# A change to a kernel

A Trainium2 kernel in Tile. Each change is traced through the code before it is run; then its result is given, and at the end why.

## The inputs

From the reference program:

~~~python
D_MODEL = 1024
BATCH = 1
SEQ = 128
DEPTH = 2
DEC_BATCH = 1
DEC_SEQ = 1024
PAST_LEN = 128
GRID_W = 64
HEAD_DIM = 64
ROPE_BASE = 10000.0
N_EVEN = (DEPTH + 1) // 2
N_ODD = DEPTH // 2
MIX_WIDTH = D_MODEL
A_HEADS = D_MODEL // 128
A_KV_HEADS = A_HEADS // 4
A_GROUP = A_HEADS // A_KV_HEADS
A_WIDTH = A_HEADS * HEAD_DIM
A_KV_WIDTH = A_KV_HEADS * HEAD_DIM
WINDOW = 128
BLOCK = 128
B_HEADS = D_MODEL // 128
B_WIDTH = B_HEADS * HEAD_DIM
DECAY_LORA = 64
AAA_LORA = 64
B_SHIFT_WIDTH = 3 * B_WIDTH + DECAY_LORA + AAA_LORA
C_HEADS = D_MODEL // 128
C_QK_DIM = 64
C_V_DIM = 2 * C_QK_DIM
C_WIDTH = C_HEADS * C_V_DIM
EVEN_IN = A_WIDTH + 2 * A_KV_WIDTH + A_WIDTH + B_SHIFT_WIDTH + B_WIDTH
ODD_IN = 2 * (C_HEADS * 2 * C_QK_DIM) + C_WIDTH + C_WIDTH
NORM_EPS = 1e-6
RWKV_LN_EPS = 64e-5
SUBLN_EPS = 1e-5
NEG_INF = -1e30
kernel_name = "hybrid_diffusion_prefix_step"
F32 = jnp.float32
~~~

The reference program's inputs, by name, type and shape:

~~~text
x_prompt: float32 [1, 128, 1024]
x_sample: float32 [1, 1024, 1024]
cache_a_k: float32 [1, 1, 128, 2, 64]
cache_a_v: float32 [1, 1, 128, 2, 64]
state_rwkv: float32 [1, 1, 2, 8, 64, 64]
cache_c_k: float32 [1, 1, 128, 8, 128]
cache_c_v: float32 [1, 1, 128, 8, 128]
c: float32 [1, 1024]
c_ctx: float32 [1024]
ada_w: float32 [2, 1024, 3072]
ada_b: float32 [2, 3072]
norm_pre: float32 [2, 1024]
norm_post: float32 [2, 1024]
w_out: float32 [2, 1024, 1024]
even_w_in: float32 [1, 1024, 3456]
a_sink: float32 [1, 8]
b_mu: float32 [1, 1664]
b_w0: float32 [1, 2, 512]
b_w2: float32 [1, 2, 64, 512]
b_a0: float32 [1, 2, 512]
b_a2: float32 [1, 2, 64, 512]
b_kk: float32 [1, 512]
b_ka: float32 [1, 512]
b_rk: float32 [1, 512]
b_ln_w: float32 [1, 512]
b_ln_b: float32 [1, 512]
odd_w_in: float32 [1, 1024, 4096]
c_lq1: float32 [1, 64]
c_lk1: float32 [1, 64]
c_lq2: float32 [1, 64]
c_lk2: float32 [1, 64]
c_subln: float32 [1, 128]
~~~

## The kernel

This version passes the check below. Parts that the changes do not touch are left out, as marked.

~~~python
import math
from contextlib import ExitStack
import numpy as np
import concourse.bass as bass
import concourse.tile as tile
from concourse import mybir
from concourse._compat import with_exitstack
F32 = mybir.dt.float32
F32R = mybir.dt.float32r
I32 = mybir.dt.int32
AF = mybir.ActivationFunctionType
ALU = mybir.AluOpType
AX = mybir.AxisListType
PSUM = bass.MemoryType.PSUM
DRAM = bass.MemoryType.DRAM
P = 128
D = 1024
KT = D // P
NT = 9
TOK = NT * P
THIRD = 384
# ... lines 22 to 33 left out
def rope_tables():
# ... lines 35 to 37 left out
    row = (t // 64).astype(np.float32)[:, None] * inv[None]
# ... lines 39 to 120 left out
def hybrid_step(ctx: ExitStack, tc: tile.TileContext, I, O, stop=99):
    nc = tc.nc
    PE, VE, AE, GE, SP = nc.tensor, nc.vector, nc.scalar, nc.gpsimd, nc.sync
# ... lines 124 to 128 left out
    def space(name, bufs, **kw):
        return tc.tile_pool(name=name, bufs=bufs, reuse_waits="tile", **kw)
    uid = [0]
    def tl(pool, shape, tag, dt=F32, bufs=None):
        uid[0] += 1
        kw = {} if bufs is None else {"bufs": bufs}
        return pool.tile(list(shape), dt, tag=tag, name=f"{tag}_{uid[0]}", **kw)
    cp = ctx.enter_context(space("cp", 1))
    dp = ctx.enter_context(tc.tile_pool(name="dp", bufs=1, space=DRAM))
# ... lines 138 to 148 left out
    def load_cst(pool, *names):
        a, b = CST[names[0]][0], sum(CST[names[-1]])
        c = tl(pool, [P, b - a], f"cst{names[0]}", bufs=1)
        SP.dma_start(c, I["cst"][:, a:b])
        return [c[:, CST[n][0] - a:sum(CST[n]) - a] for n in names]
    rope_view = lambda c: c.rearrange("p (s t d) -> p s t d", s=2, t=8)
    def zipped(a, na, b, nb):
        x = y = 0
        while a is not None or b is not None:
            if b is None or (a is not None and x * nb <= y * na):
                x += 1
                if next(a, 0) == 0:
                    a = None
                    continue
            else:
                y += 1
                if next(b, 0) == 0:
                    b = None
                    continue
            yield
    def after(*works):
# ... lines 170 to 175 stand in the diff
    def some(work, n):
        for _ in range(n):
            if work is not None and next(work, 0) == 0:
                return
            yield
    def silu2(pool, x, out, tag="sge"):
        e = tl(pool, [P, x.shape[1]], tag, bufs=2)
        AE.activation(e, x, AF.Tanh, scale=0.5)
        VE.scalar_tensor_tensor(out, e, 1.0, x, op0=ALU.add, op1=ALU.mult)
    def rsqrt(pool, v):
        n = v.shape[1]
        y, t = tl(pool, [P, n], f"rsy{n}", bufs=2), tl(pool, [P, n], f"rst{n}", bufs=2)
        VE.tensor_scalar(t.bitcast(I32), v.bitcast(I32), 1, None, op0=ALU.logical_shift_right)
        VE.tensor_scalar(y.bitcast(I32), t.bitcast(I32), -1, 0x5F3759DF, op0=ALU.mult, op1=ALU.add)
        for _ in range(3):
            VE.tensor_tensor(t, y, y, ALU.mult)
            VE.scalar_tensor_tensor(t, t, -0.5, v, op0=ALU.mult, op1=ALU.mult)
            VE.scalar_tensor_tensor(y, t, 1.5, y, op0=ALU.add, op1=ALU.mult)
        return y
    def load_split(src, hi, lo, n, raw_pool, step=1024):
        for j in range(0, n, step):
# ... lines 197 to 199 left out
            AE.copy(hi[:, j:j + w], raw[:, :w])
            GE.tensor_tensor(lo[:, j:j + w], raw[:, :w], hi[:, j:j + w].bitcast(F32), ALU.subtract)
    sc = tl(cp, [P, 16], "sc")
    cin = pc("c", 0, 16)
    silu2(cp, cin, sc)
    VE.tensor_scalar(sc, sc, 0.5, None, op0=ALU.mult)
    gs = [tl(cp, [P, KT, 2], f"gs{l}") for l in range(2)]
    sh = [tl(cp, [P, KT, 2], f"sh{l}") for l in range(2)]
    gate = [tl(dp, [2, D], f"gate{l}") for l in range(2)]
    for l in range(2):
# ... lines 210 to 222 stand in the diff
            ps = tl(psum, [P, 512], tag)[:, 0:2]
            PE.transpose(ps, row, ident[:2, :2])
            m, j = (c + i) // 8, (c + i) % 8
            b = pc("adab", 24 * l + c + i)
            if m == 0:
                VE.tensor_scalar(sh[l][:, j], ps, b, None, op0=ALU.add)
            elif m == 1:
                VE.tensor_scalar(gs[l][:, j], ps, b, pc("npre", 8 * l + j), op0=ALU.add, op1=ALU.mult)
            else:
                VE.tensor_scalar(gcol[:, l, :, j], ps, b, pc("npost", 8 * l + j), op0=ALU.add, op1=ALU.mult)
            yield
    def mod_gate(l, psum, tag, rows):
        pt = tl(psum, [P, 512], tag)
        PE.transpose(pt[:16, :P], gcol[:, l].rearrange("p r c -> p (r c)"), ident)
        row = rows()[:16, :P]
        VE.tensor_copy(row, pt[:16, :P])
        SP.dma_start(gate[l].rearrange("r (c n) -> (r c) n", n=P), row)
    def sumsq(junk, x, out):
        AE.activation(junk, x, AF.Square, accum_out=out)
    def prenorm_third(l, i, xs, pool, psum, hh, hl):
        ss = tl(pool, [P, 3], "ss")
        for j, x in enumerate(xs):
            sumsq(tl(pool, [P, D], "junk"), x, ss[:, j:j + 1])
        VE.tensor_scalar(ss, ss, 1.0 / D, EPS, op0=ALU.mult, op1=ALU.add)
        rs = rsqrt(pool, ss)
        xn = []
        for j, x in enumerate(xs):
# ... lines 250 to 271 left out
        for _ in proj_steps(*args):
            pass
    def proj_T(psum, hh, hl, wh, wl, tag="ps"):
# ... lines 275 to 282 left out
    def weights(pool, src, n, tag, raw_pool, step=1024, bufs=None):
        hi, lo = (tl(pool, [P, KT, n], tag + e, F32R, bufs) for e in "hl")
        load_split(src.rearrange("p k n -> p (k n)"), hi.rearrange("p k n -> p (k n)"),
                   lo.rearrange("p k n -> p (k n)"), KT * n, raw_pool, step)
        return hi, lo
    def rope_apply(pool, rope, ps, n, t, outs):
# ... lines 289 to 292 left out
        if t is None:
            for i, out in enumerate(outs):
                AE.copy(out, twice(ps, i))
# ... lines 296 to 306 left out
        for i, out in enumerate(outs):
            GE.tensor_tensor(out, twice(a, i), twice(b, i), ALU.add)
    yT0 = tl(dp, [D, TOK], "yT0")
    yT1 = tl(dp, [D, TOK], "yT1")
# ... lines 311 to 316 stand in the diff
    VE.tensor_scalar(nsink, sink, -1.0, None, op0=ALU.mult)
    def dup(ap):
        return ap.rearrange("p (o d) -> p o d", o=1).to_broadcast([ap.shape[0], 2, ap.shape[1]])
    def stack_split(dst, src):
        AE.copy(dst, src)
        VE.tensor_tensor(dst[64:], src[64:], dst[64:].bitcast(F32), ALU.subtract)
    def dup_split(hi, lo, src):
        h2, l2 = (v.rearrange("p (o d) -> p o d", o=2) for v in (hi, lo))
        AE.copy(h2, dup(src))
        VE.tensor_tensor(l2, dup(src), h2.bitcast(F32), ALU.subtract)
    def gate_T(pool, psum, hh, hl, wh, wl, out):
# ... lines 328 to 333 stand in the diff
        GE.memset(pad[:, P + 1:P + 3], 0.0)
        for j, ps in proj_T(psum, hh, hl, *w):
            a = P if j == 0 else 0
            if a:
                AE.copy(pad[:, 1:P + 1], ps[:, :P])
            AE.copy(pad[:, THIRD * j + a + 3:THIRD * j + THIRD + 3], ps[:, a:THIRD])
            yield
        n = TOK + 2
        s, m = tl(pool, [P, n], "bs", bufs=1), tl(pool, [P, n], "bm", bufs=1)
        GE.tensor_tensor(s, pad[:, 0:n], pad[:, 2:n + 2], ALU.add)
        AE.activation(m, pad[:, 1:n + 1], AF.Copy, scale=mu2[:, 0, i:i + 1])
        VE.scalar_tensor_tensor(m, s, mu2[:, 1, i:i + 1], m, op0=ALU.mult, op1=ALU.add)
# ... lines 346 to 351 stand in the diff
        AE.activation(s, m, AF.Square, scale=pc("kk", i - 4))
        at = lambda t: slice(P * t + 2 * (t > 0), P * t + 2 * (t > 0) + P)
        yb = tl(pool, [P, 2 * NT, 64], "yb", bufs=1)
        def norms():
            pss = tl(p_tr, [P, 512], "pt")
            for t in range(NT):
                PE.matmul(pss[:, 2 * t:2 * t + 2], s[:, at(t)], ind, start=True, stop=True)
# ... lines 359 to 362 left out
            AE.copy(yb, y.rearrange("p (n o) -> p n o", o=1).to_broadcast([P, 2 * NT, 64]))
# ... lines 364 to 367 left out
        def scale3(t0):
# ... lines 369 to 372 left out
            for lo, hi in ((0, 1), (1, 3)) if t0 == 0 else ((0, 3),):
                c = slice(at(t0 + lo).start, at(t0 + hi - 1).stop)
                VE.scalar_tensor_tensor(m[:, c], m[:, c], pc("kk", i - 4), pt[:, P * lo:P * hi], op0=ALU.mult,
                                        op1=ALU.mult)
        later += [None, norms, scale]
    def transposed(blocks, wp, rp, pool, psum, p_tr, hh, hl, ind):
# ... lines 379 to 385 stand in the diff
                work = b_block(i, now, later, pool, psum, p_tr, hh, hl, ind)
            else:
                o = tl(pool, [P, TOK + 4], "bo")[:, :TOK]
                work = gate_T(pool, psum, hh, hl, *now, o)
            for _ in work:
                yield
                f = later.pop(0) if later else None
                if f:
                    f()
            if kind != "b":
                SP.dma_start(gaT[P * i:P * i + P] if kind == "a" else pbT[P * (13 + i):P * (14 + i)], o)
        for f in later:
# ... lines 398 to 400 left out
    def a_group(g, hh, hl, wp, rp, ap, psum, rope, idb, msk):
        p_pr, p_tr, p_s, p_o = psum
        wh, wl = weights(wp, I["wa"][g], THIRD, "wa", rp, bufs=1)
        kst = tl(ap, [P, TOK], "kst", F32R)
        vh, vl = tl(ap, [P, NT, P], "vh", F32R), tl(ap, [P, NT, P], "vl", F32R)
        kr, vr = tl(ap, [P, P], "kr"), tl(ap, [P, 64], "vr")
        SP.dma_start(kr, I["akT"][g])
        SP.dma_start(vr, I["av"][:, g])
        stack_split(kst[:, 0:P], kr)
# ... lines 410 to 435 left out
        def near(t):
            if t == 0:
                return [(0, kp)], [(vph, vpl)], []
            lo, hi = max(1, t - 1), min(8, t + 1)
# ... lines 440 to 470 left out
        def values(t):
            kv = near(t)[1]
            pr = [prs.pop((t, hp)) for hp in range(2)]
# ... lines 474 to 477 left out
            def parts(j):
# ... lines 479 to 496 left out
            for e in range(2):
                s = slice(64 * e, 64 * e + 64)
# ... lines 499 to 501 left out
        for k in range(NT + 2):
# ... lines 503 to 505 left out
            if 2 <= k:
                yield from values(k - 2)
# ... lines 508 to 515 left out
    VE.tensor_scalar(mu2[:, 0], pc("mu", 0, 13), -1.0, 1.0, op0=ALU.mult, op1=ALU.add)
    VE.tensor_scalar(mu2[:, 1], pc("mu", 0, 13), 0.5, None, op0=ALU.mult)
    with ExitStack() as ph1:
        hp = ph1.enter_context(space("hT0", 1))
        hh, hl = tl(hp, [P, KT, TOK], "hh", F32R), tl(hp, [P, KT, TOK], "hl", F32R)
        with ExitStack() as su:
# ... lines 522 to 528 stand in the diff
                for t in range(3 * i, 3 * i + 3):
                    x = tl(xp, [P, D], "x", bufs=4)
                    SP.dma_start(x, I["x"][P * t:P * t + P])
                    xs.append(x)
                prenorm_third(0, i, xs, xp, ps, hh, hl)
        wp = ph1.enter_context(space("wp", 2))
        rp = ph1.enter_context(space("rp", 2))
        ap = ph1.enter_context(space("ap", 1))
        bp = ph1.enter_context(space("bp", 2))
        psum = [ph1.enter_context(space(n, b, space=PSUM))
                for n, b in (("ppr", 2), ("ptr", 3), ("psc", 1), ("ppo", 1))]
        left, right, rope = load_cst(bp, "left", "right", "rope")
        ind, = load_cst(rp, "ones")
        ind = ind[:, 0:P:64]
# ... lines 543 to 546 left out
        for i, n in enumerate((left, right)):
            VE.tensor_copy(msk[i], n)
        def mixer_a():
            for g in range(2):
                yield from a_group(g, hh, hl, wp, rp, ap, psum, rope, idb, msk)
        blocks = [("a", 0), ("a", 1)] + [("b", i) for i in (4, 0, 5, 1, 6)] + [("a", 2), ("a", 3)] + [
            ("b", i) for i in (7, 2, 3, 12, 8, 9, 10, 11)] + [("g", i) for i in range(4)]
        rest = transposed(blocks, wp, rp, bp, psum[0], psum[1], hh, hl, ind)
        run(some(rest, 7), 1, None, 1)
# ... lines 556 to 560 left out
    class Out:
# ... lines 562 to 564 left out
        def load(s, n):
            k0 = len(s.w)
            p = s.pools.enter_context(space(f"ow{s.l}{k0}", 1, side="right"))
            for k in range(k0, k0 + n):
                hi, lo = tl(p, [P, D], f"wo{k}h", F32R), tl(p, [P, D], f"wo{k}l", F32R)
# ... lines 570 to 577 left out
    def out_tile(out, t, yT, res, pool, banks):
        yh, yl = tl(pool, [P, KT, P], "yh", F32R), tl(pool, [P, KT, P], "yl", F32R)
        y, x = tl(pool, [P, KT, P], "yt", bufs=2 - out.l), tl(pool, [P, D], "xr", bufs=1)
        SP.dma_start(y, yT[:, P * t:P * t + P].rearrange("(k p) n -> p k n", p=P))
        SP.dma_start(x, res)
        AE.copy(yh, y)
        VE.tensor_tensor(yl, y, yh.bitcast(F32), ALU.subtract)
# ... lines 585 to 587 left out
        for j in range(2):
            w = slice(512 * j, 512 * j + 512)
            for k, (wh, wl) in enumerate(out.w):
                PE.matmul(pss[j], yh[:, k], wh[:, w], start=k == 0, stop=False)
                PE.matmul(pss[j], yh[:, k], wl[:, w], start=False, stop=False)
                PE.matmul(pss[j], yl[:, k], wh[:, w], start=False, stop=k == KT - 1)
# ... lines 594 to 598 left out
        VE.tensor_tensor(v, ss[:, 0:1], ss[:, 1:2], ALU.add)
        VE.tensor_scalar(v, v, 1.0 / D, EPS, op0=ALU.mult, op1=ALU.add)
        rs = rsqrt(pool, v)
        for j in range(2):
            c = slice(512 * j, 512 * j + 512)
            VE.scalar_tensor_tensor(o[:, c], pss[j], rs[:, 0:1], out.gate[0 if t == 0 else 1][:, c], op0=ALU.mult,
                                    op1=ALU.mult)
# ... lines 606 to 612 stand in the diff
    VE.tensor_scalar(kac[:, 0], pc("ka", 0, 4), 0.5, None, op0=ALU.mult)
    VE.tensor_scalar(kac[:, 1], pc("ka", 0, 4), -0.5, 1.0, op0=ALU.mult, op1=ALU.add)
    rkh = tl(cp, [P, 4], "rkh")
    VE.tensor_scalar(rkh, pc("rk", 0, 4), 0.5, None, op0=ALU.mult)
    class Item:
        def __init__(s, pairs, start, first=True, last=True):
            s.pairs, s.start, s.first, s.last = pairs, start, first, last
            s.nl = len(pairs)
            s.steps = 8 // s.nl
        def lanes(s, d):
            w = 512 // s.nl
            for i, p in enumerate(s.pairs):
                yield p, slice(w * i, w * i + w), slice(s.start[d], s.start[d] + w)
        def chunks(s, x, d, scan=False):
            v = x.rearrange("p (x a t) -> p x a t", a=2, t=64)
            if d == 0 or scan:
                return v
            return v[:, ::-1, ::-1, ::-1] if s.nl == 1 else v[:, :, ::-1, ::-1]
        def tile_at(s, x, d):
            return 3 - x if d and s.nl == 1 else x
    half_of = lambda j: slice(64 * j, 64 * j + 64)
    low, high = (lambda j: slice(64 * j, 64 * j + 32)), (lambda j: slice(64 * j + 32, 64 * j + 64))
    four = lambda x: x.rearrange("p (x a t) -> p x a t", a=2, t=64)
# ... lines 636 to 642 stand in the diff
            x = hb(pool, [P, 512])
            for p, c, tok in it.lanes(d):
                SP.dma_start(x[:, c], pbT[P * blk(p):P * blk(p) + P, tok])
# ... lines 646 to 656 stand in the diff
            else:
                for i, p in enumerate(it.pairs):
# ... lines 659 to 666 stand in the diff
        EI = hb(pool, [P, 8, 65])
        VE.memset(EI[:, :, 0:1], 1.0)
        AE.activation(EI[:, :, 1:65], G.rearrange("p (n t) -> p n t", t=64), AF.Exp, scale=-C1)
        AE.activation(G, G, AF.Exp, scale=C1)
        AE.copy(it.D[:, d], EI[:, :, 64])
# ... lines 672 to 676 left out
        kbt = tl(pre, [P, 4, 4, 64], "kbt", bufs=2)
        bt, kt = kbt[:, :, 1:3], kbt[:, :, 0:4:3]
        VE.scalar_tensor_tensor(bt, four(ta), 1.0, order(nkk), op0=ALU.add, op1=ALU.mult)
        VE.tensor_tensor(bt, bt, four(G), ALU.mult)
        yield
        for i, p in enumerate(it.pairs):
            c = slice(512 // it.nl * i, 512 // it.nl * (i + 1))
            AE.activation(ta[:, c], ta[:, c], AF.Identity, scale=kac[:, 0, p:p + 1], bias=kac[:, 1, p:p + 1])
        ke = hb(pool, [P, 512])
        VE.tensor_tensor(four(ke), order(k), four(ta), ALU.mult)
        yield
        VE.tensor_tensor(kt, four(ke), four(G), ALU.mult)
        if d:
            vs = hb(pool, [P, 512])
            AE.copy(four(vs), order(v))
            v = vs
        it.front[d] = r, v, ke, kbt
        yield
    def b_front(it, d, pool, pre, ps_y, ps_a, vmask):
        r, v, ke, kbt = it.front[d]
        if d == 0:
            it.q, it.kb = {}, {}
# ... lines 699 to 722 stand in the diff
                pn = tl(ps_y, [P, 4, P], "py")
                for i, src in enumerate((kbt[:, x, 0:2].rearrange("p a t -> p (a t)"),
                                         kbt[:, x, 2:4].rearrange("p a t -> p (a t)"), v[:, P * x:P * x + P],
                                         zr[:, x, 0].rearrange("p a t -> p (a t)"))):
                    PE.transpose(pn[:, i], src, ident)
                AE.copy(it.kb[d][:, 2 * x:2 * x + 2], pn[:, 0:2])
                AE.copy(it.VU[:, x, d], pn[:, 2:3].to_broadcast([P, 2, P]))
                AE.copy(it.zn[:, d, x], pn[:, 3])
                yield
            pa = tl(ps_a, [P, 2, 2, 2, 2, 64], "pa")
            for x in (x0, x0 + 1):
                for a in range(2):
                    for h in range(2):
                        s = half_of(h)
# ... lines 737 to 744 left out
            it.tail = VE.tensor_tensor(it.q[d][:, 2 * x0:2 * x0 + 4].rearrange("p c h t -> p h c t"),
                             pa.rearrange("p h x a z t -> p h (x a) z t")[:, :, :, 1], mk(1, 4), ALU.mult)
            yield
            pv = tl(ps_y, [P, 2, 2, 64], "py")
            for x in (x0, x0 + 1):
                for h in range(2):
                    for a in range(2):
                        PE.matmul(pv[half_of(1 - a), x - x0, h], it.za[half_of(a), a, d, x, h],
                                  it.VU[half_of(a), x, d, a, half_of(h)], start=True, stop=True)
            AE.copy(it.av[:, d, x0:x0 + 2], pv.rearrange("p x h v -> p x (h v)"))
# ... lines 755 to 757 left out
    def b_subst(it, pre, eye):
        mp, rpb = tl(pre, [P, 32, 32], "mp"), tl(pre, [P, 16, 32], "rp")
        tmp = tl(pre, [P, 136], "tmp")
        za = units(it)
        SP.dma_start(rpb.rearrange("p t i -> p (t i)"), eye)
        for g in range(4):
            s = slice(32 * g, 32 * g + 32)
# ... lines 765 to 768 left out
        for j in range(31, 0, -1):
            t = j // 2
            n = 16 - t
            tv = tmp[:, :n * j].rearrange("p (t i) -> p t i", i=j)
# ... lines 773 to 780 stand in the diff
        for g in (0, 2, 1, 3):
# ... lines 782 to 788 stand in the diff
        yield
        pv = tl(ps_s, [P, 16, 32], "sc")
        for u in range(16):
            for e in range(2):
                PE.matmul(pv[high(e), u], za[1 - e][low(e), u, 32:64], rt11[low(e), u], start=True, stop=True)
        for e in range(2):
            AE.copy(v1[high(e)], pv[high(e)])
        yield
        pv = tl(ps_s, [P, 16, 32], "sc")
        for u in range(16):
            for e in range(2):
                PE.matmul(pv[low(e), u], v1[high(e), u], Rt[high(e), u, 32:64], start=True, stop=True)
        for e in range(2):
            AE.copy(Rt[low(e), :, 32:64], pv[low(e)])
        yield
        De = tl(pre, [P, 2, 8], "De")
# ... lines 805 to 818 stand in the diff
                             pe[:, e].rearrange("p d x t -> p (d x) t"),
                             De[:, :, 1 - e:8:2].rearrange("p d (x o) -> p (d x) o", o=1).to_broadcast([P, 8, 64]),
                             ALU.mult)
        yield
        for d in range(2):
            pt = tl(ps_s, [P, 4, 2, 64], "sc")
            for x in range(4):
                for h in range(2):
                    for e in range(2):
                        PE.matmul(pt[half_of(e), x, h], Rt[half_of(e), 8 * d + 2 * x + h],
                                  it.av[half_of(e), d, x, half_of(h)], start=True, stop=True)
            for e in range(2):
                AE.copy(it.VU[half_of(e), :, d, 1 - e], pt[half_of(e)].rearrange("p x h v -> p x (h v)"))
            yield
    def b_scan(it, lanes, H0, ring, ps_s, ps_y):
        S = {l: H0 for l in lanes}
        G = dict(S)
        for i in range(it.steps):
            for l in lanes:
                x, a = (l, i) if it.nl > 1 else (i // 2, i % 2)
                c, e = 2 * x + a, half_of(1 - a)
                ps = tl(ps_s, [P, 2, 2, P], "sc")
                pu, ph = ps[:, 0], ps[:, 1]
                if G[l] is not None:
                    for d in range(2):
                        PE.matmul(pu[e, d], it.E[:, d, c], G[l][:, d], start=True, stop=True)
# ... lines 845 to 849 left out
                for h in range(2):
# ... lines 851 to 853 left out
                    else:
                        it.tail = VE.tensor_tensor(Gn[s, :, s], S[l][s, :, s], ph[s, :, s], ALU.add)
                for d in range(2):
                    AE.activation(Sn[:, d], Gn[:, d], AF.Copy, scale=it.D[:, d, c:c + 1])
                for d in range(2):
                    rev = (lambda v: v[..., ::-1]) if d else (lambda v: v)
                    if S[l] is not None:
                        PE.matmul(yp[:, d], S[l][:, d], rev(it.zr[d][:, x, 1, 1 - a]), start=True, stop=False)
                    for h in range(2):
                        PE.matmul(yp[half_of(h), d], it.VU[:, x, d, a, half_of(h)], rev(it.q[d][:, c, h]),
                                  start=S[l] is None, stop=True)
                for d in range(2):
                    o = part_of(it, d).start + P * it.tile_at(x, d) + 64 * (1 - a if d else a)
                    yv = it.y[:, o:o + 64]
                    if o in it.done:
                        VE.tensor_tensor(yv, yv, yp[:, d], ALU.add)
                    else:
                        AE.copy(yv, yp[:, d])
                        it.done.add(o)
                S[l], G[l] = Sn, Gn
                yield
        it.state = S
    def b_finish(it, pool, ps_s, ones, cen, ind):
        for q in range(1 if it.nl > 1 else 2):
            part = slice(512 * q, 512 * q + 512)
# ... lines 879 to 889 stand in the diff
            yield
            pss = tl(ps_s, [P, 512], "sc")
            for t in range(4):
                PE.matmul(pss[:, 2 * t:2 * t + 2], sq[:, P * t:P * t + P], ind, start=True, stop=True)
            w = tl(pool, [P, 8], "csv", bufs=2)
            VE.tensor_scalar(w, pss[:, :8], 1.0 / 64, RWKV_EPS, op0=ALU.mult, op1=ALU.add)
            rs = rsqrt(pool, w)
            yield
            yb = sq
            AE.copy(yb.rearrange("p (n t) -> p n t", t=64),
# ... lines 900 to 906 stand in the diff
            for j in range(4):
                PE.transpose(pt[:, P * j:P * j + P], yb[:, P * j:P * j + P], ident)
            for p, c, tok in lanes:
                VE.scalar_tensor_tensor(yc[:, c], yc[:, c], pc("lnw", p), pt[:, c], op0=ALU.mult, op1=ALU.mult)
                VE.scalar_tensor_tensor(yc[:, c], yc[:, c], pc("lnb", p), v[:, c], op0=ALU.add, op1=ALU.add)
            VE.scalar_tensor_tensor(yc, yc, 0.5, gb, op0=ALU.mult, op1=ALU.mult)
            for p, c, tok in lanes:
                SP.dma_start(yT0[P * (4 + p):P * (5 + p), tok], yc[:, c])
            yield
    with ExitStack() as ph2:
        bc = ph2.enter_context(space("bc", 1))
        pool = ph2.enter_context(space("bpool", 1))
        early = ph2.enter_context(ExitStack())
        pre = early.enter_context(space("bpre", 1, side="right"))
        ps_a = ph2.enter_context(space("bpa", 2, space=PSUM))
        ps_y = ph2.enter_context(space("bpy", 2, space=PSUM))
        ps_s = ph2.enter_context(space("bps", 2, space=PSUM))
        hb = lambda pl, shape: tl(pl, shape, "hb", bufs=NHB)
        ones, cen, ma = load_cst(bc, "ones", "cen", "ma")
        eye = I["cst"][:, CST["eye"][0]:sum(CST["eye"])]
        ind = ones[:, 0:P:64]
        Rt = tl(pre, [P, 16, 64], "Rt")
        GE.memset(Rt, 0.0)
        states = {"G": [tl(bc, [P, 2, P], f"G{i}") for i in range(3)], "S": [tl(bc, [P, 2, P], f"S{i}") for i in range(3)]}
# ... lines 931 to 933 left out
        turn = {"G": 0, "S": 0}
        def ring(n):
            turn[n] += 1
            return states[n][turn[n] % 3]
# ... lines 938 to 948 stand in the diff
            b = Item([p], (P + 512, P), first=False)
            b.prev = a
# ... lines 951 to 957 stand in the diff
                H0 = ring("S")
                for h in range(2):
                    SP.dma_start(H0[half_of(h), :, half_of(h)], I["st"][it.pairs[0]][half_of(h)])
            else:
                H0 = it.prev.state[0]
            if it.nl == 1:
                yield from b_scan(it, [0], H0, ring, ps_s, ps_y)
                return
            for lanes in ([0, 1], [2, 3]):
                yield from b_scan(it, lanes, None, ring, ps_s, ps_y)
                for l in lanes:
# ... lines 969 to 975 stand in the diff
            return b_subst(items[i], pre, eye) if i < len(items) else None
# ... lines 977 to 988 stand in the diff
                    yield from mod_chunks(l, c, 1, pre, ps_y, "py", rows)
# ... lines 990 to 1021 stand in the diff
    with space("lam2", 1) as lq:
        lamr = tl(lq, [P, 4, 64], "lamr")
        SP.dma_start(lamr.rearrange("p a b -> p (a b)"), I["lam"].rearrange("o a b -> o (a b)").to_broadcast([P, 256]))
        lamp, lame = tl(lq, [P, 2, 64], "lamp"), tl(lq, [P, 2], "lame")
        VE.tensor_tensor(lamp, lamr[:, 0:4:2], lamr[:, 1:4:2], ALU.mult)
        VE.reduce_sum(lame, lamp, axis=AX.X)
        AE.activation(lame, lame, AF.Exp)
        VE.tensor_tensor(nlam, lame[:, 1:2], lame[:, 0:1], ALU.subtract)
    VE.tensor_scalar(nlam, nlam, -LAM_INIT, None, op0=ALU.add)
    subl = tl(lp, [P, 1], "subl")
    VE.tensor_scalar(subl, pc("subln"), 0.5 * (1.0 - LAM_INIT), None, op0=ALU.mult)
    one = tl(lp, [P, 2], "one")
    VE.memset(one, 1.0)
    def split(hi, lo, src):
        AE.copy(hi, src)
        VE.tensor_tensor(lo, src, hi.bitcast(F32), ALU.subtract)
# ... lines 1038 to 1040 left out
    def c_project(h, hd, hh, hl, wp, rp, ap, psum, rope):
        p_pr, p_tr, p_s, p_o = psum
        wh, wl = weights(wp, I["wc"][h], THIRD, "wc", rp, 512)
        hd.kst = tl(ap, [P, 2, TOK], "kst", F32R)
# ... lines 1045 to 1080 left out
        for _ in range(KDEL):
# ... lines 1082 to 1125 left out
        VE.reduce_sum(li, sums, axis=AX.X)
# ... lines 1127 to 1129 left out
        VE.scalar_tensor_tensor(p[0], p[1], r, p[0], op0=ALU.mult, op1=ALU.add)
# ... lines 1131 to 1166 left out
        ps = tl(psum[0], [P, 512], "ps")[:, :THIRD]
# ... lines 1168 to 1175 left out
        AE.activation(g, ps, AF.Tanh, scale=0.5)
        VE.scalar_tensor_tensor(g, g, 1.0, ps, op0=ALU.add, op1=ALU.mult)
        yield
    def c_norm(h, i, hd, ap, psum):
# ... lines 1180 to 1182 left out
        sq = tl(ap, [P, THIRD], "sq", bufs=1)
# ... lines 1184 to 1191 left out
        VE.tensor_scalar(v, v, SUB_EPS, None, op0=ALU.add)
# ... lines 1193 to 1205 left out
        pr = tl(p_tr, [P, 3, P], "pt")
# ... lines 1207 to 1210 left out
        VE.scalar_tensor_tensor(g, o, subl, g, op0=ALU.mult, op1=ALU.mult)
# ... lines 1212 to 1214 left out
    C_GROUPS = [(0,)] + [(t, t + 1) for t in range(1, NT, 2)]
    def c_group(h, g, heads, ap, psum):
# ... lines 1217 to 1219 left out
        last = g + 1 == len(C_GROUPS)
# ... lines 1221 to 1223 left out
    with ExitStack() as ph3:
        hp = ph3.enter_context(space("hT1", 1))
        hh, hl = tl(hp, [P, KT, TOK], "hh", F32R), tl(hp, [P, KT, TOK], "hl", F32R)
        with ExitStack() as su:
            xp = su.enter_context(space("su1", 2))
# ... lines 1229 to 1259 left out
            todo = []
# ... lines 1261 to 1269 left out
        rp = ph3.enter_context(space("rc", 2))
        ap = ph3.enter_context(space("ac", 2))
        psum = [ph3.enter_context(space(n, b, space=PSUM))
                for n, b in (("cpr", 2), ("ctr", 2), ("csc", 1), ("cpo", 1))]
# ... lines 1274 to 1318 left out
        def last(ts):
# ... lines 1320 to 1333 left out
def kernel(**inputs):
# ... lines 1335 to 1338 left out
    I = {n: nc.dram_tensor(f"in_{n}_dram", a.shape, mybir.dt.from_np(a.dtype), kind="ExternalInput").ap()
# ... lines 1340 to 1348 left out
~~~

## The check

Each version is built for the chip and then run in the instruction-level simulator with its race detector on. The run must end, and the outputs must be finite and agree with the reference within bounds. A version can fail by a data race, a semaphore race, a deadlock, NaN or inf, wrong values, a read of memory that it has not written, or a refusal by the build. The simulator fills memory that was never written with NaN and refuses most reads of bytes that still belong to an earlier tile. Tile gives a tile its slot at its first write; tiles of one tag take their slots in the order in which the code first writes them, while other ready work may be reordered; a deadlock over slots is found when the kernel is built.

## Change 1, to the kernel above

~~~diff
--- before.py
+++ after.py
@@ -170,6 +170,14 @@
         for w in works:
             if w is not None:
                 yield from w
+    def timeline(*parts):
+        todo = [(a, i) for i, (w, n, a, b) in enumerate(parts) if w is not None]
+        while todo:
+            t, i = min(todo)
+            todo.remove((t, i))
+            w, n, a, b = parts[i]
+            if next(w, 0) != 0:
+                todo.append((t + (b - a) / n, i))
     def run(*works):
         for _ in zipped(*works):
             pass
@@ -210,13 +218,15 @@
         b = pc("adab", 24 * l + 8, 8)
         VE.tensor_scalar(b, b, 1.0, None, op0=ALU.add)
     gcol = tl(cp, [P, 2, 2, 8], "gcol")
-    def mod_chunks(l, c, n, pool, psum, tag, rows):
-        w = tl(pool, [P, KT, P * n], "adaw", bufs=2)
-        SP.dma_start(w, I["ada_w"][l][:, P * c:P * c + P * n].rearrange("(k p) n -> p k n", p=P))
+    def mod_chunks(l, c, n, pool, psum, tag, rows, bufs=2):
+        w = []
+        for k in range(0, KT, 4):
+            w.append(tl(pool, [P, 4, P * n], "adaw", bufs=bufs))
+            SP.dma_start(w[-1], I["ada_w"][l][P * k:P * k + 512, P * c:P * c + P * n].rearrange("(k p) n -> p k n", p=P))
         for i in range(n):
             pr = tl(psum, [P, 512], tag)[0:2, 0:P]
             for k in range(KT):
-                PE.matmul(pr, sc[:, 2 * k:2 * k + 2], w[:, k, P * i:P * i + P], start=k == 0, stop=k == KT - 1)
+                PE.matmul(pr, sc[:, 2 * k:2 * k + 2], w[k // 4][:, k % 4, P * i:P * i + P], start=k == 0, stop=k == KT - 1)
             row = rows()[:2, :P]
             AE.copy(row, pr)
             yield
@@ -311,6 +321,8 @@
     x1d = tl(dp, [TOK, D], "x1d")
     pbT = tl(dp, [21 * P, TOK], "pbT")
     gaT = tl(dp, [512, TOK], "gaT")
+    lowT = tl(dp, [P, 2, TOK], "lowT")
+    loraT = tl(dp, [P, 2, 2, 2, 512], "loraT")
     sink = tl(cp, [P, 8], "sink")
     SP.dma_start(sink, I["sink"].to_broadcast([P, 8]))
     nsink = tl(cp, [P, 8], "nsink")
@@ -328,6 +340,26 @@
         for i, ps in proj_T(psum, hh, hl, wh, wl):
             silu2(pool, ps[:, :THIRD], out[:, THIRD * i:THIRD * i + THIRD])
             yield
+    def low_rank(m, z, pool):
+        if z == 0:
+            AE.activation(m[:64], m[:64], AF.Tanh)
+        for c, t in ((slice(0, P), slice(0, P)), (slice(P + 2, TOK + 2), slice(P, TOK))):
+            SP.dma_start(pbT[P * 12 + 64 * z:P * 12 + 64 * z + 64, t], m[64 * z:64 * z + 64, c])
+        x = tl(pool, [P, TOK + 4], "bo")[:, :TOK]
+        for e in range(2):
+            SP.dma_start(x[64 * e:64 * e + 64], pbT[P * 12 + 64 * z:P * 12 + 64 * z + 64])
+        o = tl(pool, [P, TOK + 2], "bs", F32R, bufs=1)[:, :TOK]
+        stack_split(o, x)
+        SP.dma_start(lowT[:, z], o.bitcast(F32))
+    def lora_split(z, pool):
+        x = tl(pool, [P, TOK + 4], "bo")[:, :1024]
+        for e in range(2):
+            SP.dma_start(x[64 * e:64 * e + 64], I["lora"][64 * z:64 * z + 64].rearrange("p a n -> p (a n)"))
+        hi, lo = (tl(pool, [P, TOK + 2], n, F32R, bufs=1)[:, :1024] for n in ("bs", "bm"))
+        AE.copy(hi, x)
+        VE.tensor_tensor(lo, x, hi.bitcast(F32), ALU.subtract)
+        for i, v in enumerate((hi, lo)):
+            SP.dma_start(loraT[:, z, i].rearrange("p a n -> p (a n)"), v.bitcast(F32))
     def b_block(i, w, later, pool, psum, p_tr, hh, hl, ind):
         pad = tl(pool, [P, TOK + 4], "bo")
         GE.memset(pad[:, 0:TOK + 4:TOK + 3], 0.0)
@@ -346,6 +378,9 @@
         def store(x, blk):
             SP.dma_start(pbT[P * blk:P * blk + P, 0:P], x[:, 0:P])
             SP.dma_start(pbT[P * blk:P * blk + P, P:TOK], x[:, P + 2:TOK + 2])
+        if i == 12:
+            later += [lambda z=z: low_rank(m, z, pool) for z in range(2)]
+            return
         store(m, i)
         if not 4 <= i < 8:
             return
@@ -379,7 +414,7 @@
         src = {"a": I["wga"], "b": I["wpb"], "g": I["wgb"]}
         load = lambda b: weights(wp, src[b[0]][b[1]], P, "wg", rp)
         w = load(blocks[0])
-        later = []
+        later = [lambda z=z: lora_split(z, pool) for z in range(2)]
         for n, (kind, i) in enumerate(blocks):
             now, w = w, load(blocks[n + 1]) if n + 1 < len(blocks) else None
             if kind == "b":
@@ -522,7 +557,7 @@
             xp = su.enter_context(space("su", 2))
             ps = su.enter_context(space("psu", 4, space=PSUM))
             for j in range(4):
-                for _ in mod_chunks(0, 4 * j, 4, xp, ps, "ps", lambda: tl(xp, [P, P], "mrow")):
+                for _ in mod_chunks(0, 4 * j, 4, xp, ps, "ps", lambda: tl(xp, [P, P], "mrow"), 4):
                     pass
             for i in range(3):
                 xs = []
@@ -606,7 +641,7 @@
             GE.tensor_tensor(o[:, c], o[:, c], x[:, c], ALU.add)
         return o
     C1 = 0.5 * math.exp(-0.5)
-    NHB = 12
+    NHB = 11
     half = tl(cp, [P, 16], "half")
     VE.tensor_scalar(half, pc("w0", 0, 16), 0.5, None, op0=ALU.mult)
     kac = tl(cp, [P, 2, 4], "kac")
@@ -636,7 +671,7 @@
     def part_of(it, d):
         a = 0 if it.nl > 1 else it.start[d] - P
         return slice(a, a + 512)
-    def b_prep(it, d, wal, lora, pool, pre, ps_y, rmask):
+    def b_prep(it, d, pool, pre, ps_y, rmask):
         if d == 0:
             it.zr, it.front, it.D = {}, {}, tl(pool, [P, 2, 8], "D", bufs=3)
         def load(blk):
@@ -646,11 +681,17 @@
             return x
         k, nkk, r, v = load(lambda p: 4 + p), load(lambda p: 17 + p), load(lambda p: p), load(lambda p: 8 + p)
         order = lambda x: it.chunks(x, d)
-        def low_rank(row, w0, out):
-            ps = tl(ps_y, [P, 512], "py")
-            for p, c, tok in it.lanes(d):
-                PE.matmul(ps[:, c], lora[row:row + 64, d, P * p:P * p + P], wal[row:row + 64, tok], start=True,
-                          stop=True)
+        low = tl(pool, [P, 2, 512], "low", F32R)
+        for p, c, tok in list(it.lanes(d))[:1]:
+            SP.dma_start(low.bitcast(F32)[:, :, :512 // it.nl], lowT[:, :, tok])
+        ps = [tl(ps_y, [P, 512], "py") for _ in range(2)]
+        for p, c, _ in it.lanes(d):
+            lora = tl(pool, [P, 4, P], "lora", F32R)
+            SP.dma_start(lora.bitcast(F32), loraT[:, :, :, d, P * p:P * p + P].rearrange("p z e n -> p (z e) n"))
+            for z in range(2):
+                for e in range(2):
+                    PE.matmul(ps[z][:, c], lora[:, 2 * z + e], low[:, z, :512 // it.nl], start=e == 0, stop=e == 1)
+        def low_rank(ps, w0, out):
             if it.nl == 1:
                 w = w0 + it.pairs[0]
                 AE.activation(four(out), order(ps), AF.Tanh, scale=0.5, bias=half[:, w:w + 1])
@@ -659,8 +700,8 @@
                     AE.activation(four(out)[:, i], order(ps)[:, i], AF.Tanh, scale=0.5,
                                   bias=half[:, w0 + p:w0 + p + 1])
         G, ta = hb(pool, [P, 512]), hb(pool, [P, 512])
-        low_rank(0, 4 * d, G)
-        low_rank(64, 8 + 4 * d, ta)
+        low_rank(ps[0], 4 * d, G)
+        low_rank(ps[1], 8 + 4 * d, ta)
         VE.tensor_scalar(G, G, 1.0, None, op0=ALU.add)
         VE.tensor_tensor_scan(G, rmask, G, 0.0, op0=ALU.mult, op1=ALU.add)
         yield
@@ -699,24 +740,17 @@
             it.VU = tl(pool, [P, 4, 2, 2, P], "VU", bufs=3)
             it.zn, it.av = tl(pre, [P, 2, 4, P], "zn", bufs=2), tl(pre, [P, 2, 4, P], "av", bufs=2)
             it.za = tl(pre, [P, 2, 2, 4, 2, 64], "za", bufs=2)
-            if it.first:
-                it.kbs, it.seen = tl(pool, [P, 512 if it.nl > 1 else 1024], "kbs", bufs=2), set()
-            else:
-                it.kbs, it.seen = it.prev.kbs, it.prev.seen
-        it.q[d] = tl(pool, [P, 8, 2, 64], f"q{d}", bufs=3 - d)
-        it.kb[d] = tl(pool, [P, 8, P], f"kb{d}", bufs=3 - d)
+            it.kbs = tl(dp, [2, P, 512 if it.nl > 1 else 1024], "kbs", bufs=2) if it.first else it.prev.kbs
+        it.q[d] = tl(pool, [P, 8, 2, 64], f"q{d}", bufs=3)
+        it.kb[d] = tl(pool, [P, 8, P], f"kb{d}", bufs=3)
         order = lambda x: it.chunks(x, d)
         zr = it.zr[d]
-        part = part_of(it, d)
-        fresh = part.start not in it.seen
-        it.seen.add(part.start)
-        kd = it.kbs[:, part] if fresh else hb(pool, [P, 512])
+        kd = hb(pool, [P, 512])
         for i, p in enumerate(it.pairs):
             w = slice(None) if it.nl == 1 else slice(i, i + 1)
             VE.scalar_tensor_tensor(order(kd)[:, w], four(ke)[:, w], rkh[:, p:p + 1], order(r)[:, w], op0=ALU.mult,
                                     op1=ALU.mult)
-        if not fresh:
-            VE.tensor_tensor(it.kbs[:, part], it.kbs[:, part], kd, ALU.add)
+        SP.dma_start(it.kbs[d][:, part_of(it, d)], kd)
         yield
         for x0 in (0, 2):
             for x in (x0, x0 + 1):
@@ -773,8 +807,6 @@
             GE.tensor_tensor(tv, mp[:, j:j + 1, 0:j].to_broadcast([P, n, j]),
                              rpb[:, t:16, j:j + 1].to_broadcast([P, n, j]), ALU.mult)
             GE.tensor_tensor(rpb[:, t:16, 0:j], rpb[:, t:16, 0:j], tv, ALU.add)
-            if j % 3 == 0:
-                yield
         it.rpb = rpb
     def b_invert(it, Rt, pool, pre, ps_s, ps_a):
         rpb, za = it.rpb, units(it)
@@ -782,7 +814,9 @@
             s = slice(32 * g, 32 * g + 32)
             o = 32 * (g % 2)
             behind(VE.transpose(Rt[s, :, o:o + 32].rearrange("p u (c o) -> p c o u", o=2),
-                                rpb[s].rearrange("p c i -> p (c i)")), it.wait)
+                                rpb[s].rearrange("p c i -> p (c i)")),
+                   [getattr(n, "tail", None) for n in it.near])
+        it.free = True
         rt11, v1 = hb(pool, [P, 16, 32]), hb(pool, [P, 16, 32])
         for e in range(2):
             VE.transpose(rt11[low(e)], Rt[low(e), :, 0:32])
@@ -805,14 +839,13 @@
         VE.memset(De, -0.5)
         w = 1 if it.nl == 1 else 2
         VE.tensor_scalar(De[:, :, 1:8:w], it.D[:, :, 0:7:w], -0.5, None, op0=ALU.mult)
-        it.E = tl(pool, [P, 2, 8, 64], "E")
+        it.E = tl(pool, [P, 2, 8, 64], "E", bufs=2)
         pe = tl(ps_a, [P, 2, 2, 4, 64], "pa")
         for d in range(2):
             for x in range(4):
-                for h in range(2):
-                    for e in range(2):
-                        PE.matmul(pe[half_of(h), e, d, x], it.zn[half_of(e), d, x, half_of(h)],
-                                  Rt[half_of(e), 8 * d + 2 * x + h], start=True, stop=True)
+                for h, e in ((0, 0), (1, 1), (0, 1), (1, 0)):
+                    PE.matmul(pe[half_of(h), e, d, x], it.zn[half_of(e), d, x, half_of(h)],
+                              Rt[half_of(e), 8 * d + 2 * x + h], start=True, stop=True)
             yield
         for e in range(2):
             VE.tensor_tensor(it.E[:, :, 1 - e:8:2].rearrange("p d x t -> p (d x) t"),
@@ -879,11 +912,14 @@
             lanes = [(p, c, slice(t.start - it.start[0] + (512 * q + P if it.nl == 1 else 0),
                                   t.stop - it.start[0] + (512 * q + P if it.nl == 1 else 0)))
                      for p, c, t in it.lanes(0)]
-            yc, sq, gb, v = (hb(pool, [P, 512]) for _ in range(4))
+            yc, sq, v, kd, gb = (hb(pool, [P, 512]) for _ in range(5))
+            SP.dma_start(kd, it.kbs[0][:, part])
+            SP.dma_start(gb, it.kbs[1][:, part])
             ps = tl(ps_s, [P, 512], "sc")
             PE.matmul(ps, cen, it.y[:, part], start=True, stop=True)
             AE.activation(sq, ps, AF.Square)
             AE.copy(yc, ps)
+            VE.tensor_tensor(kd, kd, gb, ALU.add)
             for p, c, tok in lanes:
                 SP.dma_start(gb[:, c], pbT[P * (13 + p):P * (13 + p) + P, tok])
                 SP.dma_start(v[:, c], pbT[P * (8 + p):P * (8 + p) + P, tok])
@@ -900,7 +936,7 @@
                     rs.rearrange("p (n o) -> p n o", o=1).to_broadcast([P, 8, 64]))
             yield
             pb = tl(ps_s, [P, 512], "sc")
-            PE.matmul(pb, ones, it.kbs[:, part], start=True, stop=True)
+            PE.matmul(pb, ones, kd, start=True, stop=True)
             VE.tensor_tensor(v, pb, v, ALU.mult)
             yield
             pt = tl(ps_s, [P, 512], "sc")
@@ -938,11 +974,6 @@
         rmask = tl(bc, [P, 512], "rmask")
         GE.memset(rmask, 1.0)
         GE.memset(rmask[:, 0:512:64], 0.0)
-        lora = tl(bc, [P, 2, 512], "lora")
-        SP.dma_start(lora, I["lora"])
-        wal = tl(bc, [P, TOK], "wal")
-        SP.dma_start(wal, pbT[P * 12:P * 13])
-        AE.activation(wal[0:64], wal[0:64], AF.Tanh)
         items = []
         for p in range(4):
             a = Item([p], (P, P + 512), last=False)
@@ -951,7 +982,7 @@
             items += [a, b]
         items.append(Item([0, 1, 2, 3], (0, 0)))
         def scan_all(it):
-            it.y = tl(pool, [P, 512 if it.nl > 1 else 1024], "y") if it.first else it.prev.y
+            it.y = tl(pool, [P, 512 if it.nl > 1 else 1024], "y", bufs=2) if it.first else it.prev.y
             if it.nl > 1:
                 H0 = None
             elif it.first:
@@ -969,7 +1000,7 @@
                     for h in range(2):
                         SP.dma_start(O["st"][it.pairs[l]][half_of(h)], it.state[l][half_of(h), :, half_of(h)])
         def prep(i, d):
-            return b_prep(items[i], d, wal, lora, pool, pre, ps_y, rmask) if i < len(items) else None
+            return b_prep(items[i], d, pool, pre, ps_y, rmask) if i < len(items) else None
         def front(i, d):
             return b_front(items[i], d, pool, pre, ps_y, ps_a, ma) if i < len(items) else None
         def subst(i):
@@ -977,12 +1008,13 @@
         def invert(i):
             if i >= len(items):
                 return None
-            items[i].wait = [getattr(items[j], "tail", None) for j in (i - 1, i + 1) if 0 <= j < len(items)]
+            items[i].near = [items[j] for j in (i - 1, i + 1) if 0 <= j < len(items)]
             return b_invert(items[i], Rt, pool, pre, ps_s, ps_a)
         for it in items:
             it.done = it.prev.done if not it.first else set()
         rows = lambda: tl(pre, [16, P], "mrow")
-        MAIN, SIDE = (27, 36), 40
+        TS, TI, TE = (-0.01, 0.85), (0.34, 1.15), (-0.04, 0.42)
+        TF0, TP1, TF1, TB, TP0, M = (0.08, 0.32), (0.06, 0.38), (0.36, 0.72), 0.75, (0.79, 1.18), 8
         def mods():
             for l, a in ((0, 16), (1, 0)):
                 for c in range(a, 24):
@@ -990,32 +1022,33 @@
                 mod_gate(l, ps_y, "py", rows)
         mod = mods()
         one = lambda work, n: run(work, 12, some(mod, n), n)
-        one(prep(0, 0), 8)
+        one(prep(0, 0), 4)
         one(front(0, 0), 2)
-        one(prep(0, 1), 8)
+        one(prep(0, 1), 4)
         one(front(0, 1), 2)
         sub = subst(0)
-        one(prep(1, 0), 8)
+        one(prep(1, 0), 4)
         run(sub, 11, front(1, 0), 12)
-        one(prep(1, 1), 8)
+        one(prep(1, 1), 4)
         run(invert(0), 8, front(1, 1), 12)
-        one(prep(2, 0), 8)
         sub = subst(1)
-        next(sub)
+        one(prep(2, 0), 4)
+        run(sub, 1, None, 1)
+        done = None
         for i, it in enumerate(items):
             if i + 1 == len(items):
                 one(None, 99)
                 early.close()
                 w0 = Out(0)
                 w0.load(5)
-            finish = b_finish(it, pool, ps_s, ones, cen, ind) if it.last else None
-            run(after(zipped(scan_all(it), 8, sub, 11), zipped(invert(i + 1), 8, finish, 10)), MAIN[it.last],
-                zipped(after(zipped(front(i + 2, 0), 12, prep(i + 2, 1), 5),
-                             zipped(front(i + 2, 1), 12, prep(i + 3, 0), 5)), 34, some(mod, 6), 6), SIDE)
-            sub = subst(i + 2)
-            next(sub, None) if sub else None
+            timeline((scan_all(it), it.steps * it.nl, *TS), (invert(i + 1), 8, *TI), (done, 5 if it.nl > 1 else 10, *TE),
+                     (front(i + 2, 0), 12, *TF0), (prep(i + 2, 1), 5, *TP1), (front(i + 2, 1), 12, *TF1),
+                     (subst(i + 2), 2, TB, TB + 0.01), (prep(i + 3, 0), 5, *TP0), (some(mod, M), M, 0, 1))
+            done = b_finish(it, pool, ps_s, ones, cen, ind) if it.last else None
+        run(done, 1, None, 1)
     if stop <= 2:
         SP.dma_start(O["d0"], yT0)
+        w0.pools.close()
         return
     lp = ctx.enter_context(space("lam", 1))
     nlam = tl(lp, [P, 1], "nlam")
~~~

### Trace

**Step 1. Hunks in order.**
- `timeline`: a new interleaver keyed on (time, index).
- `mod_chunks`: two `adaw` half tiles per call, `bufs` 2 or 4.
- `lowT`, `loraT`: new DRAM tiles.
- `low_rank`, `lora_split`: phase-1 helpers on tags `bo`, `bs`, `bm`.
- `b_block` and `transposed`: block 12 queues `low_rank`; `later` starts with two `lora_split`.
- Setup call: passes `4` for `bufs`.
- `NHB` 12 to 11.
- `b_prep`: tiles `low` and `lora`, F32R matmuls, two `py` banks at once.
- `b_front`: `kbs` moves to DRAM with `bufs=2`; `q1`, `kb1` get 3 slots.
- `b_subst`: inner yields go. `b_invert`: waits read late through `near`; `E` gets 2 slots; `pe` order changes.
- `b_finish`: five `hb` tiles, sum of two `kbs` halves.
- Phase 2: `wal` and `lora` go, `y` gets 2 slots, the schedule is replaced, `done` is carried one trip.

**Step 2. `timeline`.** A generator here yields None, and `None != 0` keeps it in `todo`; exhaustion gives 0 and drops it. Tuples differ in `i`, so `min` never compares more. All parts run to the end before the loop returns.

**Step 3. `mod_chunks`.** k=0 loads rows 0:512, k=4 loads 512:1024; `w[k // 4][:, k % 4]` finds k=5 in tile 1, plane 1. Both slots of `bufs=2` belong to one call with n=1, and the next call's writes wait for its matmuls. Setup keeps 4 × 8192 B, equal to the former 2 × 16384 B.

**Step 4. Is `lora_split` right, and does `bo` have room?** `I["lora"]` rows 64z.. land in both halves of `x` (2·512 = 1024 columns); `hi` is the rounding, `lo` the rest, stored at `loraT[:, z, 0]` and `[:, z, 1]`. Block a0 holds one `bo` through its three yields. `x` for z=0 takes the other slot; z=1 can take it once z=0's copy and subtraction end. Slots come from a free pool, so nothing waits on a0's own tile.

**Step 5. `low_rank` for block 12.** It queues two entries, popped at block 8's first two yields. Could block 8's `m` overwrite block 12's first? It is written after the third `proj_T` trip, later in code than both pops. `bs` order is s12, o(z0), o(z1), s8; o(z0) frees after its DMA. pad8 stays live, and x(z1) reuses x(z0)'s slot, which needs only o(z0). No cycle. `x` is read from `pbT` rows that the two stores cover: columns 0:128 and 128:1152. `stack_split` reads `src[64:]` and `dst[64:]`, one start quadrant.

**Step 6. The new matmuls.** `low` is [hi(x); x−hi(x)] for each z, and `lora[:, 2*z+e]` is a hi or lo plane repeated in both halves. Two matmuls sum (hi+lo)ᵀ(xhi+xlo), the whole product. `rearrange("p z e n -> p (z e) n")` merges strides 2048 and 1024, which is legal. With nl=4 every lane has the same `tok`, so loading only the first lane's 128 columns suffices. Lane p's start clears the bank's bits as the Trainium skill's PSUM page says, but the earlier lane's pair in that bank has already stopped, so its data stays.

**Step 7. Is the F32R load legal?** The skill's DMA page says a cast, including to float32r, needs SWDGE. `low.bitcast(F32)` and `loraT` are both F32, so SP moves plain bytes. Those bytes were written by F32R-output instructions, so they are already rounded. Whether the builder wants a rounding instruction directly before the matmul is not printed; this remains a small risk.

**Step 8. Space.** `q1`, `kb1`, `E`, `y` add 4 × 4096; `low` 4096; `lora` 2048; `kbs` gives back 8192, one `hb` 2080. `pool` grows by 12256. `bc` gives back 4096 + 4608 = 8704, `pre` 4096. Net −544 B while `pre` lives. After `early.close()` the printed `pre` tiles, about 56 KB, leave, and five weight pairs need 40960 B. It fits as far as printed.

**Step 9. Generator order.** Is `b_subst` still a generator? If no yield remained, `subst(i + 2)` would run eagerly, before `it.za` exists. The old weight was 11. The counts for `b_invert` (8) and `b_finish` (10 for two parts) equal yields. The removed yields at j=30,27,…,3 are 10, so one stands in lines 765-768, matching `next(sub)`. Those lines are left out, so this is an inference.
`prep(i+2,1)` steps at 0.06, 0.124, 0.188, 0.252, 0.316, and sets `front[1]` by 0.316; `front(i+2,1)` starts at 0.36. `front(i+2,0)` uses `front[0]` from the previous trip. `subst` at 0.75 follows the front's end near 0.72. `invert(i+1)` at 0.34 uses `rpb` from the previous trip, or from the prologue for i=0.

**Step 10. Slots across items.** During trip i: `E` i and i+1, 2 slots; `VU`, `q`, `kb` i..i+2, 3 slots; `zn`, `av`, `za` i+1 and i+2, 2 slots. `D(i+3)` waits for `scan(i)`, which takes no `hb` and never needs `D(i+3)`. `rp` of i+2 is written at 0.75, after `invert(i+1)` read it.

**Step 11. `kbs` with `bufs=2`.** Pair p's first write is at trip 2p−2, time 0.08, while pairs p−1 and p−2 are live. The second part of `finish(p−2)` loads at 0.19, later in code. Is there a cycle through `hb`? The front holds one `hb` (`kd`); `r` and `ke` free once `kd` is computed. Once EI has ended and `bt` is computed, `prep` holds k, r, v, G, ta, five, until `ke` is written. Part 1 needs kd and gb: 1 + 5 + 2 = 8 ≤ 11. The front's transposes do not read `kd`, so its `v` frees as well. No cycle.

**Step 12. The `hb` peak.** At 0.06: three carried, five of finish part 0, six of prep make 14. Finish part 0 takes no more `hb` and drains alone. The tiles that need later allocations are 3 + 6 = 9, then front's `kd` makes 10. Once that `kd` is computed, r and ke are free, so EI makes 1 + 6 + 1 plus the releasable `v`, 9. It holds.

**Step 13. `kbs` values.** Item a writes `kbs[0]` 0:512 and `kbs[1]` 512:1024; item b the other two. Every quarter is written before `finish`. The sum precedes the reuse of `gb`, and Tile orders that.

**Step 14. PSUM and engine order.** `ps` takes both `py` slots; both are freed by Tanh into G and ta, already ordered in `hb`. `pe` has bank e written only by row tile e, so the reordered pair (0,0),(1,1) never puts two row tiles in one bank, the case the skill's PSUM page warns of. `near` tails are instructions emitted earlier on VectorE, so the added edges point backwards.

**Step 15. Weighing.** No fault stands. The riskiest new access is to `hb`, closed by `yc, sq, v, kd, gb` fitting beside the six held tiles while `kd` and `gb` load first. The F32R load and the unseen yield remain as residual doubt. The forecast is a pass.

Verdict before the run: it passes the check (chance of passing: 75 in 100).

### Result

The version passed the check.

## Why change 1 passed

A near version deadlocked:

~~~text
DeadlockException: Deadlock detected!
Tile De_1485_8547 (needed by I-8548, InstMemset from kernel.py::802) is waiting for a slot of tag 'De' of pool 'bpre' (bufs=1); all of that tag's slots are held by De_1354_7738.
Tile hb_1308_7425 (needed by I-7426, InstMemset from kernel.py::670) is waiting for a slot of tag 'hb' of pool 'bpool' (bufs=12); all of that tag's slots are held by hb_1292_7389, hb_1293_7391, hb_1294_7393, hb_1295_7395, hb_1296_7397, hb_1297_7398, hb_1300_7407, hb_1301_7409, hb_1302_7411, hb_1303_7413, hb_1304_7415, hb_1305_7416.
[cut]
~~~

From that version to this one (the hunks that bear on the fault; 15 others are left out):

~~~diff
--- before.py
+++ after.py
@@ -171,4 +171,12 @@
             if w is not None:
                 yield from w
+    def timeline(*parts):
+        todo = [(a, i) for i, (w, n, a, b) in enumerate(parts) if w is not None]
+        while todo:
+            t, i = min(todo)
+            todo.remove((t, i))
+            w, n, a, b = parts[i]
+            if next(w, 0) != 0:
+                todo.append((t + (b - a) / n, i))
     def run(*works):
         for _ in zipped(*works):
@@ -609,5 +642,5 @@
         return o
     C1 = 0.5 * math.exp(-0.5)
-    NHB = 12
+    NHB = 11
     half = tl(cp, [P, 16], "half")
     VE.tensor_scalar(half, pc("w0", 0, 16), 0.5, None, op0=ALU.mult)
@@ -983,5 +1014,6 @@
             it.done = it.prev.done if not it.first else set()
         rows = lambda: tl(pre, [16, P], "mrow")
-        MAIN, SIDE, AHEAD = (16, 24), 44, 2
+        TS, TI, TE = (-0.01, 0.85), (0.34, 1.15), (-0.04, 0.42)
+        TF0, TP1, TF1, TB, TP0, M = (0.08, 0.32), (0.06, 0.38), (0.36, 0.72), 0.75, (0.79, 1.18), 8
         def mods():
             for l, a in ((0, 16), (1, 0)):
@@ -1013,10 +1042,9 @@
                 w0 = Out(0)
                 w0.load(5)
-            scan = scan_all(it)
-            main = after(some(scan, AHEAD), zipped(scan, 8 - AHEAD, invert(i + 1), 8),
-                         b_finish(it, pool, ps_s, ones, cen, ind) if it.last else None)
-            side = after(front(i + 2, 0), front(i + 2, 1), next_subst(i) if i + 2 < len(items) else None,
-                         zipped(prep(i + 3, 0), 5, prep(i + 3, 1), 5))
-            run(main, MAIN[it.last], zipped(side, 34, some(mod, 6), 6), SIDE)
+            timeline((scan_all(it), it.steps * it.nl, *TS), (invert(i + 1), 8, *TI), (done, 5 if it.nl > 1 else 10, *TE),
+                     (front(i + 2, 0), 12, *TF0), (prep(i + 2, 1), 5, *TP1), (front(i + 2, 1), 12, *TF1),
+                     (subst(i + 2), 2, TB, TB + 0.01), (prep(i + 3, 0), 5, *TP0), (some(mod, M), M, 0, 1))
+            done = b_finish(it, pool, ps_s, ones, cen, ind) if it.last else None
+        run(done, 1, None, 1)
     if stop <= 2:
         SP.dma_start(O["d0"], yT0)
~~~

The place that could most easily break is tag `hb`. One `b_prep` first writes six of its slots, `k`, `nkk`, `r`, `v`, `G` and `ta`, and then needs a seventh for `EI`. None of the six is released before `EI` is filled: `ke` and the later `G` products come after it.

The near version ran `zipped(prep(i + 3, 0), 5, prep(i + 3, 1), 5)`, so both preps took six before either reached `EI`. The message shows this: `hb_1292` to `hb_1297` and `hb_1300` to `hb_1305` fill all 12 slots. `hb_1308`, wanted by the `InstMemset` at `VE.memset(EI[:, :, 0:1], 1.0)`, is a thirteenth. The waiting `De` slot is likely a consequence.

This version places the preps apart: `TP1` runs from 0.06 to 0.38, and `TP0` starts at 0.79, so one prep ends before the next begins. With three tiles carried, six of the prep, the front's `kd` and `EI`, the count is 11, exactly `NHB`. The deferred finish writes its first five tiles before that prep does, and its second five at 0.19, after `EI` at 0.124.

The deciding rule comes from the stated check and the message: a tag's slots go out in code order, and a full set whose holders need another slot of it deadlocks.

The trace in hindsight. Steps 11 and 12 decided it by counting `hb` with one prep in flight beside the finish; the counts 14, 9, 10 and 8 recompute, as do step 8's −544 B and step 9's times. Step 12 reaches 10 and adds `EI` only once `r` and `ke` are free; before those releases it makes 11, and no step counts the late `prep(i + 3, 0)`. Step 9's remaining yield, step 5's pop at block 8 and part of step 10's scan claim rested on left-out lines. The pass settles step 7's doubt for this build and simulator: the F32R load was accepted. A run on the chip: not run.

To carry over. When a schedule interleaves generators that share one slot tag, add up what each holds at the point where it next needs a slot of that tag, and check that one of them can always get it.
